# A change to a kernel

A Trainium2 kernel in raw Bass. Each change is traced through the code before it is run; then its result is given, and at the end why.

## The inputs

From the reference program:

~~~python
D_MODEL = 1024
BATCH = 1
SEQ = 512
DEPTH = 1
CTX_LEN = 256
GRID_W = 64
NORM_EPS = 1e-6
A_GROUPS = 8
A_WIDTH = 1024
A_GW = A_WIDTH // A_GROUPS
A_CHUNK = 128
B_HEADS = 8
B_HEAD_DIM = 128
B_WIDTH = B_HEADS * B_HEAD_DIM
B_CHUNK = 64
SHORT_CONV = 3
D_FF = 2816
FFN_CONV = 3
OFF_K = 0
OFF_V = OFF_K + B_WIDTH
OFF_BA = OFF_V + B_WIDTH
OFF_Q = OFF_BA + 4 * B_HEADS
OFF_Z = OFF_Q + B_WIDTH
OFF_U = OFF_Z + B_WIDTH
OFF_AV = OFF_U + A_WIDTH
OFF_GA = OFF_AV + A_WIDTH
OFF_GB = OFF_GA + D_MODEL
IN_COLS = OFF_GB + D_MODEL
STATE_COLS = OFF_Q
_first_inputs = first_inputs
_narrow_inputs = first_inputs
DEPTH_2 = 2
HEAD_DIM = 64
NA_HEADS = 8
NA_WIDTH = NA_HEADS * HEAD_DIM
WIN_R = 8
WIN_C = 16
GQA_Q_HEADS = 8
GQA_KV_HEADS = 2
GQA_GROUP = GQA_Q_HEADS // GQA_KV_HEADS
GQA_WIDTH = GQA_Q_HEADS * HEAD_DIM
GQA_KV_WIDTH = GQA_KV_HEADS * HEAD_DIM
Q_BLOCK = 128
ROPE_THETA = 10000.0
ROT_AXIS = HEAD_DIM // 2
EPS = 1e-6
KV_COLS = 2 * NA_WIDTH + 2 * GQA_KV_WIDTH
def setup_inputs(seed=0):
    out = dict(first_inputs(seed))
    for name, value in second_inputs(seed + 1).items():
        if name != "x":
            out[name + "_2"] = value
    return out
def setup_inputs(seed=0):
    import zlib
    import numpy as np
    out = dict(_drawn_inputs(seed))
    spreads = {}
    factors = {'ctx_2': 8.0,
     'b_ada_2': 8.0,
     'norm_g_2': 8.0,
     'q_norm_a_2': 8.0,
     'k_norm_a_2': 8.0,
     'q_norm_b_2': 8.0,
     'k_norm_b_2': 8.0,
     'rpb_2': 8.0}
    for name, (base, spread) in spreads.items():
        noise = np.random.default_rng([zlib.crc32(name.encode()), seed]).standard_normal(out[name].shape)
        drawn = base * np.exp(spread * noise) if base else spread * noise
        out[name] = jnp.asarray(drawn.astype(out[name].dtype))
    for name, factor in factors.items():
        out[name] = (out[name] * factor).astype(out[name].dtype)
    return out
~~~

## The kernel

This version passes the check below. Parts that the changes do not touch are left out, as marked.

~~~python
from contextlib import ExitStack
import concourse.bass as bass
import numpy as np
from concourse import mybir
F32 = mybir.dt.float32
ACT = mybir.ActivationFunctionType
ALU = mybir.AluOpType
AX_X = mybir.AxisListType.X
P = 128
D = 1024
KT = D // P
SEQ, CTX = 512, 256
TOK = SEQ + CTX
# ... lines 14 to 19 left out
FT = FF // P
# ... lines 21 to 35 left out
START = {"G": 2, "u": 4, "xo": 4, "xd": 4, "b2_z": 4, "b2_xo": 8}
STREAMED = (0, 1, 2, 4)
SUMS = {0: KT + 1, 1: 2 * KT + 2, 2: 3 * KT + 5, 4: 4 * KT + 6}
# ... lines 39 to 63 left out
def down_at(p, c):
    return N_UP + 3 * p + c
MOD_RING = 4
B_GATE1, B_NORM2, B_ADA, B_ALL = 0, 8, 32, 80
VEC = {}
_n = 0
for _name, _w in (("cond", 16), ("cond2", 16), ("norm1", 8), ("norm2", 8), ("final", 8), ("b_mod", 48),
                  ("b_ada", 48), ("norm_2", 16), ("conv", 72), ("onorm", 1), ("fconv", 66), ("fbias", 22),
# ... lines 72 to 87 left out
def build(nc, a_stream, a_vecs, a_ident, a_con1, a_con2, a_x, a_ctx, a_ctx2, a_wba, a_lnrows, a_ws, a_bs, a_bias,
          a_mods, a_conds, a_out):
    ctx = ExitStack()
    with ctx:
# ... lines 92 to 95 left out
        def s(name):
            if name not in sems:
                sems[name] = ctx.enter_context(nc.semaphore(name))
            return sems[name]
# ... lines 100 to 121 left out
        X = keep.take(KT, TOK)
        H = keep.take(KT, TOK)
        modT = keep.take(48, 2)
        adaT = keep.take(48, 2)
        gmod = keep.take(KT, 2)
# ... lines 127 to 129 left out
        sqb = keep.take(2, TOK)
# ... lines 131 to 193 left out
        HT = fp.take(4, 4, HALF)
        WS = fp.take(4, 4 * P)
# ... lines 196 to 203 left out
        plain_sum = xp.take(SEQ)
        thirds = [*(arena[:, cf_at + n * 3 * HALF:cf_at + (n + 1) * 3 * HALF] for n in range(2)),
                  joins[:, 8 * HALF:11 * HALF], rest]
        GT = [[HT[:, n] for n in range(4)],
              [H[:, 4 * j:4 * j + 4, HALF * c:HALF * c + HALF] for j in range(2) for c in range(2)],
              [thirds[n].rearrange("p (k c) -> p k c", k=3) for n in (0, 1, 2, 3)]]
        plain_root = sqb[:, 0, 0:SEQ]
        ctx_sq = flat2(mring)[:, 0:KT * CTX].rearrange("p (k n) -> p k n", k=KT)
# ... lines 212 to 242 left out
        def vec(name, j=0, n=1):
            return vecs[:, VEC[name] + j:VEC[name] + j + n]
# ... lines 245 to 281 left out
        def biased(p, q):
# ... lines 283 to 312 left out
        def _(sp):
# ... lines 314 to 320 left out
            sp.dma_start(a_out, X[:, :, 0:SEQ]).then_inc(s("stored"), 16)
# ... lines 322 to 329 left out
        def _(pe):
# ... lines 331 to 343 left out
            def norm_sums(n, banks, wide):
                if n in STREAMED:
                    pe.wait_ge(s("sqsum"), SUMS[n])
                    m = mm(psum[:, banks[0], 0:SEQ], ones, sqb[:, 1, 0:SEQ])
                    if wide:
                        m = mm(psum[:, banks[1], 0:CTX], ones, sqb[:, 1, SEQ:TOK])
                    m.then_inc(s("nsum"), 1)
            def ctx_norm_sum(count):
                pe.wait_ge(s("sqsum"), count)
                mm(psum[:, 1, 0:CTX], ones, sqb[:, 1, SEQ:TOK]).then_inc(s("nsum"), 1)
# ... lines 354 to 370 left out
            def seven_products(n, banks, w1, w2, sums, kt, b, bt, input_sums, before=None, ready=None, second=None):
                x, y, z = banks
                a11, a12 = w1[:, 0:kt * P], w1[:, kt * P:2 * kt * P]
                part(x, a11, b[0][0], kt, True, False, ready).then_inc(s("seven"), 1)
                if before is not None:
                    before()
                    pe.wait_ge(s("join"), 3 * n - 1)
                pe.wait_ge(s(input_sums[0]), input_sums[1])
                pe.wait_ge(s("wsum"), 4 * n + 1)
                part(z, sums[:, 0], bt[0], kt, True, False).then_inc(s("seven"), 1)
                part(y, a12, b[1][0], kt, True, True, None if ready is None else (ready[0], ready[1] + kt))\
                    .then_inc(s("seven"), 1)
                if second is not None:
                    second()
                pe.wait_ge(s("wsum"), 4 * n + 2)
# ... lines 386 to 388 left out
                part(x, sums[:, 1], bt[1], kt, False, False).then_inc(s("seven"), 1)
                pe.wait_ge(s("wsum"), 4 * n + 3)
                pe.wait_ge(s("snap"), 3 * n + 2)
                part(z, sums[:, 3], b[1][1], kt, False, True).then_inc(s("seven"), 1)
                pe.wait_ge(s("wsum"), 4 * n + 4)
                pe.wait_ge(s("snap"), 3 * n + 3)
                part(x, sums[:, 2], bt[2], kt, False, False).then_inc(s("seven"), 1)
            def last_product(n, x, w2, kt, bt, slots, input_sums=None):
                if input_sums is not None:
                    pe.wait_ge(s("hsum"), input_sums)
                pe.wait_ge(s("join"), 3 * n + 3)
                part(x, w2[:, kt * P:2 * kt * P], bt[3], kt, False, True).then_inc(s("used"), slots)
# ... lines 401 to 472 left out
            for i in range(HEADS):
# ... lines 474 to 503 left out
                for l in range(LEVELS):
# ... lines 505 to 516 left out
                    if l == 0:
                        if i:
                            steps(T_HEAD + 2, range(KT - 1, KT), 6, 7, i)
                        continue
# ... lines 521 to 572 left out
                for n in range(CH):
                    if n:
                        for d in range(2):
                            c = walk(d)[n]
                            pe.wait_ge(s("S"), 10 * i + 2 * (n - 1) + d + 1)
                            mm(psum[:, 2 + 2 * d, 0:P], kT[:, coff(c):coff(c) + P], S[:, d, n, :]).then_inc(s("X"), 1)
# ... lines 579 to 650 left out
            def half_sum(h):
                pe.wait_ge(s("sqsum"), SUMS[1] + h)
                mm(psum[:, 4 + h, 0:CTX], ones, sqb[:, 1, halves[h]]).then_inc(s("nsum"), 1)
            for j in range(KT):
                pe.wait_ge(s("xo"), j - 3 + 4)
                if j < KT - 1:
                    product(T_OUT + j, MG, 4 + j % 4, None, ready=None if j else ("mg", FREE))
                    continue
# ... lines 659 to 678 left out
            def up_pair(n, x, t, i=None, before=True):
# ... lines 680 to 682 left out
                seven_products(n, (4 + x, 6, 7), weights(pe, t, i, 4), weights(pe, t + 1, i, 4), WS, 4, H4, HTq,
# ... lines 684 to 687 left out
                for j in range(2):
                    up_pair(2 * i + 1 + j, 1 - j, T_UP + 4 + 2 * j, i)
            last_product(N_UP - 1, 4, weights(pe, T_UP + 2 * FT - 1), 4, HTq, 2)
            for p in range(4):
                d = 4 * (p % 2)
                if p == 1:
                    pe.wait_ge(s("G"), FT + 2)
                elif p >= 2:
                    pe.wait_ge(s("xd"), 2 * (p - 1) + 4)
                if p == 2:
                    pe.wait_ge(s("nln"), ROOTS["2c"])
                at = {n: psum[:, d + b, HALF * c:HALF * c + HALF]
                      for n, b, c in ((1, 0, 0), (2, 0, 1), (3, 1, 0), (5, 1, 1), (6, 2, 0), (4, 2, 1), (7, 3, 0))}
                for c, kt in enumerate(DOWN_K):
                    n, t = down_at(p, c), T_DOWN + 6 * p + 2 * c
                    w1, w2 = weights(pe, t), weights(pe, t + 1)
                    Gq = quarters(down_rows(c), kt, HALF)
                    def add_part(to, w, moving):
                        for k in range(kt):
                            m = mm(at[to], w[:, k * P:(k + 1) * P], moving[:, k, :], to in (1, 3, 6, 7) and not c and not k,
                                   c == 2 and k == kt - 1)
                        return m
                    if c == 2:
                        pe.wait_ge(s("G"), FT + 2)
                    add_part(1, w1[:, 0:kt * P], Gq[0][0]).then_inc(s("seven"), 1)
                    add_part(2, w1[:, kt * P:2 * kt * P], Gq[1][0]).then_inc(s("seven"), 1)
                    pe.wait_ge(s("wsum"), 4 * n + 3)
                    add_part(3, WS[:, 3], Gq[1][1]).then_inc(s("seven"), 1)
# ... lines 716 to 727 stand in the diff
            def attention(l):
                us, g = units(l), unit_base(l)
                def scores(u):
                    p, q, b = us[u]
                    if (p, q, b) == (PAIRS, 0, 0):
                        pe.wait_ge(s("b2_rd"), 10 * l + 10)
                    free = u - 2 if p < PAIRS else u - 1
                    if free > 0:
                        pe.wait_ge(s("at_ptx"), tx_before(l, free))
                        pe.wait_ge(s("at_ptc"), g + free)
                    out = score_banks(l, u)
                    def part(a, at, to, lo, hi):
                        K = KA[half(a), p, lo:hi] if p < PAIRS else KB[half(a), lo:hi]
                        return mm(out[:, to:to + hi - lo], ATT[half(a), p, at:at + P], K)
                    if q:
                        for b2 in range(CC):
                            for a in range(2):
                                m = part(a, SEQ + b2 * P, SEQ * a + CTX * b2, SEQ, TOK)
                                if b2:
                                    m.then_inc(s("at_sc"), 1)
                    elif p < PAIRS:
                        for a in range(2):
                            part(a, b * P, SEQ * a, NEAR_AT[b], NEAR_AT[b] + NEAR)
                        for a in range(2):
                            part(a, b * P, SEQ * a + NEAR, SEQ, TOK).then_inc(s("at_sc"), 1)
                    else:
                        part(0, b * P, 0, 0, SEQ)
                        part(1, b * P, SEQ + CTX, SEQ, TOK).then_inc(s("at_s1c"), 1)
                        part(1, b * P, 2 * SEQ, 0, SEQ).then_inc(s("at_sc"), 1)
# ... lines 757 to 772 left out
                def values(u):
                    p, q, b = us[u]
                    near = biased(p, q)
# ... lines 776 to 819 left out
            for l in range(2):
# ... lines 821 to 832 left out
                for k in range(KT):
                    m = near_values(k, range(XC, CH), NORMED["4c" if l else "2c"])
                    if k == 2:
                        pe.wait_ge(s("sqsum"), SUMS[4] + 1 if l else SUMS[2])
                        mm(psum[:, 0, :], ones, sqb[:, 1, 0:SEQ]).then_inc(s("nsum"), 1)
# ... lines 838 to 858 left out
                if l == 0:
                    pe.wait_ge(s("sq"), PRODUCTS[2] + 2 * KT)
                    mm(psum[:, 0, :], ones, plain_sum).then_inc(s("nsum"), 1)
# ... lines 862 to 885 left out
                pe.wait_ge(s("join"), 3 * n + 2)
# ... lines 887 to 920 left out
                def ends(n, w2, kt, bt, slots, input_sums=None):
                    return lambda: last_product(n, banks[n % 2][0], w2, kt, bt, slots, input_sums)
# ... lines 923 to 958 left out
                if l == 0:
# ... lines 960 to 972 left out
                    for k in range(KT):
                        m = mm(psum[:, slot2(3)[0], 0:SEQ], w[:, k * P:(k + 1) * P], MG2[:, k, 0:SEQ],
                               k == 0, k == KT - 1)
                        if k == 2:
                            ctx_norm_sum(SUMS[4])
# ... lines 978 to 981 left out
        def _(act):
            for name in (
                "u", "b2_hrn", "b2_tg",
            ):
                act.nop().then_inc(s(name), START.get(name, FREE))
            f = act.activation
            def norm_root(n, parts, eps=vec("eps"), to=rnorm):
# ... lines 989 to 1003 left out
            act.dma_start(X[:, :, 0:SEQ], a_x).then_inc(s("x_in"), 16)
            act.dma_start(X[:, :, SEQ:TOK], a_ctx).then_inc(s("x_in"), 16)
            act.wait_ge(s("vecs"), 16)
            f(flat(gt[:, 2])[:, 0:16], vec("cond", 0, 16), ACT.Tanh, scale=0.5).then_inc(s("condt"), 1)
            act.wait_ge(s("x_in"), 32)
            for k in range(KT):
                if k >= 2:
                    act.wait_ge(s("sqsum"), k)
                f(first_sq[:, k % 2, :], X[:, k, :], ACT.Square).then_inc(s("nsq"), 1)
# ... lines 1013 to 1023 left out
            f(vec("alog", 0, 16), vec("alog", 0, 16), ACT.Exp).then_inc(s("gab"), 1)
# ... lines 1025 to 1049 left out
            def out_root(i):
                act.wait_ge(s("osum"), i + 1)
                f(orn, psum[:, 5, :], ACT.Ln, scale=1.0 / P, bias=vec("eps")).then_inc(s("orn"), 1)
                act.wait_ge(s("orn"), 2 * i + 1)
                f(orn, orn, ACT.Exp, scale=-0.5, bias=vec("eps", 3)).then_inc(s("orn"), 1)
            centre(0, 0, cbk, 0, 1, 0)
            k_squares(0)
            for i in range(HEADS):
                act.wait_ge(s("ssum"), 2 * i + 1)
                f(sqk[:, 0:SEQ], psum[:, 0, :], ACT.Ln, bias=vec("eps", 1))
                f(sqk[:, SEQ:TOK], psum[:, 1, 0:CTX], ACT.Ln, bias=vec("eps", 1)).then_inc(s("ln"), 1)
# ... lines 1061 to 1074 left out
                f(sqq, psum[:, 4, :], ACT.Ln, bias=vec("eps", 1)).then_inc(s("ln"), 1)
                act.wait_ge(s("ln"), 2 * i + 2)
                f(sqq, sqq, ACT.Exp, scale=-0.5, bias=vec("eps", 2)).then_inc(s("rn"), 1)
# ... lines 1078 to 1119 left out
            act.dma_start(X[:, :, SEQ:TOK], a_ctx2).then_inc(s("b2load"), 16)
# ... lines 1121 to 1138 left out
            f(vst[:, 3, :], vst[:, 2, :], ACT.Ln, scale=1.0 / D, bias=vec("eps")).then_inc(s("vvar"), 1)
# ... lines 1140 to 1156 left out
            f(cf[:, 0, :], psum[:, 0, :], ACT.Identity, scale=vec("fconv", FT), bias=vec("fbias")).then_inc(s("fc"), 1)
            act.wait_ge(s("ft"), 2)
            f(gl[:, 0, :], cf[:, 0, :], ACT.Gelu_apprx_tanh).then_inc(s("fg"), 1)
            def snapshots(n, banks, snaps, w, after=True, ended=None, second=None):
                x, _, z = banks
                if after:
                    act.wait_ge(s("join"), 3 * n - 1)
                act.wait_ge(s("seven"), 6 * n + 1)
                f(snaps[0][:, 0:w], psum[:, x, 0:w], ACT.Copy).then_inc(s("snap"), 1)
                if ended is not None:
                    ended()
                act.wait_ge(s("seven"), 6 * n + 2)
                f(snaps[1][:, 0:w], psum[:, z, 0:w], ACT.Copy).then_inc(s("snap"), 1)
                if second is not None:
                    second()
                act.wait_ge(s("seven"), 6 * n + 4)
                f(snaps[2][:, 0:w], psum[:, x, 0:w], ACT.Copy).then_inc(s("snap"), 1)
            def up_tile(n, x, after=True):
                snapshots(n, (4 + x, 6, 7), snaps1, HALF, after)
                act.wait_ge(s("join"), 3 * n + 2)
                f(cf[:, x, :], up_a, ACT.Identity, scale=vecd("fconv", FT + 1 + n),
                  bias=vecd("fbias", 1 + n)).then_inc(s("fc"), 1)
                act.wait_ge(s("ft"), 2 * n + 4)
                f(gl[:, x, :], cf[:, x, :], ACT.Gelu_apprx_tanh).then_inc(s("fg"), 1)
            up_tile(0, 0, False)
            with act.Fori(0, (N_UP - 1) // 2) as i:
                act.preload_act_table_set("gelu_apprx_tanh_and_others")
                for j in range(2):
                    up_tile(2 * i + 1 + j, 1 - j)
            def first_snapshot(p):
# ... lines 1187 to 1196 stand in the diff
            first_snapshot(2)
            first_snapshot(3)
            act.wait_ge(s("xd"), 8 + 4)
            act.dma_start(con2, a_con2).then_inc(s("b2load"), 16)
            norm_root(2, ((0, SEQ, 0),), eps=vec("eps", 5))
            def head_square(l, j, block_):
                w = TOK if l == 0 or j in CTX_HEADS else SEQ
                if QK_FIRST[l] <= j < 12 and j % 2 == 0:
                    act.wait_ge(s("join"), 3 * qk_at(l, (j - QK_FIRST[l]) // 2) + 2)
                else:
                    act.wait_ge(s("b2_raw"), 13 * l + j + 1 + FREE)
                if j >= 2:
                    act.wait_ge(s("b2_hsum"), 13 * l + j - 1)
                f(hsq[:, j % 2, None, 0:w], block_[..., 0:w], ACT.Square).then_inc(s("b2_hsq"), 1)
            def head_root(l, j):
                both = l == 0 or j in CTX_HEADS
                w = TOK if both else SEQ
                act.wait_ge(s("b2_hsum"), 13 * l + j + 1)
                act.wait_ge(s("b2_qk"), 13 * l + max(j - 1, 0) + FREE)
                m = f(hrn[:, j % 2, 0:SEQ], psum[:, 4, :], ACT.Ln, scale=1.0 / HD, bias=vec("eps"))
                if both:
                    m = f(hrn[:, j % 2, SEQ:TOK], psum[:, 5, 0:CTX], ACT.Ln, scale=1.0 / HD, bias=vec("eps"))
                m.then_inc(s("b2_hrn"), 1)
                act.wait_ge(s("b2_hrn"), 13 * l + j + 1 + FREE)
                f(hrn[:, j % 2, 0:w], hrn[:, j % 2, 0:w], ACT.Exp, scale=-0.5,
                  bias=0.0).then_inc(s("b2_hex"), 1)
            def attention(l):
                us, g = units(l), unit_base(l)
# ... lines 1225 to 1258 left out
            for l in range(2):
# ... lines 1260 to 1263 left out
                if l:
                    norm_root("4c", ((SEQ, TOK, 1),))
                    norm_shift(NORMED["4c"], ((SEQ, TOK, 1),), adaT[:, 24:32, :])
                    norm_root(4, ((0, SEQ, 0),))
                norm_shift(NORMED[4 if l else 2], ((0, SEQ, 0),), adaT[:, 24 * l:24 * l + 8, :])
# ... lines 1269 to 1306 left out
                for j in range(4):
# ... lines 1308 to 1311 left out
                    act.wait_ge(s("join"), 3 * n + 2)
                    f(KA[:, 2, 0:2 * w], KA[:, 0, 0:2 * w], ACT.Tanh, scale=0.5).then_inc(s("zt"), 1)
                    act.wait_ge(s("join"), 3 * n + 3)
# ... lines 1315 to 1318 left out
                for m in range(4):
                    n = pair_at(l, N_MERGE) + 4 * m
                    for q in range(2):
                        snapshots(n + q, banks[(n + q) % 2], snaps2, w, True, ended)
                        act.wait_ge(s("join"), 3 * (n + q) + 2)
                        f(KA[:, 2 * q, 0:2 * w], KA[:, 2 * q, 0:2 * w], ACT.Tanh, scale=0.5).then_inc(s("b2_tg"), 1)
                        act.wait_ge(s("join"), 3 * (n + q) + 3)
# ... lines 1326 to 1336 left out
        def _(dve):
            for name in (
                "ob", "mb", "ma", "mg", "xo", "G", "xd", "b2_qk",
                "b2_z", "b2_mm", "b2_mg", "b2_xo", "b2_raw",
            ):
                dve.nop().then_inc(s(name), START.get(name, FREE))
            tt, ts, stt = dve.tensor_tensor, dve.tensor_scalar, dve.scalar_tensor_tensor
            def bc2(v, n):
                return v[:, :, None].to_broadcast([P, n, 2])
            def gain_times_scale(n, gain, scale):
                stt(gmod, scale, 1.0, bc2(gain, KT), ALU.add, ALU.mult).then_inc(s("gmod"), 1)
                dve.wait_ge(s("gmod"), n + 1)
            def squares_begin(n):
                if n:
                    dve.wait_ge(s("rnorm"), ROOTS[{1: 0, 2: "1b", 4: 3}[n]])
                dve.memset(sqb[:, 1, :], 0.0).then_inc(s("sqsum"), 1)
            def squares_add(n, k, w):
                at = SUMS[n] - KT
                xk = X[:, bass.ds(k, 1), 0:w]
                dve.wait_ge(s("sqsum"), k + at)
                tt(sqb[:, 0:1, 0:w], xk, xk, ALU.mult).then_inc(s("sq"), 1)
                dve.wait_ge(s("sq"), k + PRODUCTS[n] + 1)
                tt(sqb[:, 1:2, 0:w], sqb[:, 1:2, 0:w], sqb[:, 0:1, 0:w], ALU.add).then_inc(s("sqsum"), 1)
            def squares_twice(k):
                at, done = SUMS[2] - KT, PRODUCTS[2]
                xk, x2, gain = X[:, bass.ds(k, 1), 0:SEQ], sqb[:, 0, 0:SEQ], fgain[:, bass.ds(k, 1)]
                dve.wait_ge(s("sqsum"), k + at)
# ... lines 1364 to 1366 left out
                stt(sqb[:, 1, 0:SEQ], x2, gain, sqb[:, 1, 0:SEQ], ALU.mult, ALU.add).then_inc(s("sqsum"), 1)
                tt(plain_sum, plain_sum, x2, ALU.add).then_inc(s("sq"), 1)
            def norm_scale(n, parts, ks=range(KT)):
                dve.wait_ge(s("rnorm"), ROOTS[n])
                for k in ks:
                    for (a, b, j) in parts:
                        h, x, r = H[:, k, a:b], X[:, k, a:b], rnorm[:, a:b]
# ... lines 1374 to 1376 left out
                        m = stt(h, x, gmod[:, k, j:j + 1], r, ALU.mult, ALU.mult)
# ... lines 1378 to 1384 left out
            stt(cnd, flat(gt[:, 2])[:, 0:16].rearrange("p (k c) -> p k c", c=2), 1.0,
                vec("cond", 0, 16).rearrange("p (k c) -> p k c", c=2), ALU.add, ALU.mult).then_inc(s("cond"), 1)
            dve.wait_ge(s("cond"), 1)
            ts(cnd, cnd, 0.5, None, ALU.mult).then_inc(s("cond"), 1)
            squares_begin(0)
            for k in range(KT):
                dve.wait_ge(s("nsq"), k + 1)
                dve.wait_ge(s("sqsum"), k + 1)
                tt(sqb[:, 1, :], sqb[:, 1, :], first_sq[:, k % 2, :], ALU.add).then_inc(s("sqsum"), 1)
# ... lines 1394 to 1396 left out
            tt(modT[:, 0:16, :].rearrange("p (j q) c -> p j q c", q=4),
               psum[:, 4, 0:32].rearrange("p (q j c) -> p j q c", q=4, c=2),
               vec("b_mod", 0, 16).rearrange("p (j q) -> p j q", q=4)[:, :, :, None].to_broadcast([P, 4, 4, 2]), ALU.add)\
                .then_inc(s("pre_mod"), 1)
            dve.wait_ge(s("pre_mod"), 1)
            gain_times_scale(0, vec("norm1", 0, 8), modT[:, 8:16, :])
# ... lines 1403 to 1408 left out
            tt(gt[:, 4], ba[:, :, 16:32], vec("dtb", 0, 16)[:, None, :].to_broadcast([P, CH, 16]), ALU.add)\
# ... lines 1410 to 1421 left out
            stt(gt[:, 9], gt[:, 7], 1.0, gt[:, 6], ALU.is_equal, ALU.mult).then_inc(s("gs"), 1)
# ... lines 1423 to 1425 left out
            stt(gt[:, 10], gt[:, 4], 0.0, gt[:, 10], ALU.max, ALU.add).then_inc(s("gs"), 1)
            dve.wait_ge(s("gs"), 8)
            stt(gt[:, 0], gt[:, 10], -1.0, vec("alog", 0, 16)[:, None, :].to_broadcast([P, CH, 16]),
# ... lines 1429 to 1446 left out
            def outer_taps(i, j, cb, bank, cbank, at, vj):
                w0, w2 = vecd("conv", 8 * vj + i), vecd("conv", 48 + 8 * vj + i)
# ... lines 1449 to 1452 left out
                for p, c, n in parts:
                    stt(c[:, 1:n], p[:, 0:n - 1], w0, c[:, 1:n], ALU.mult, ALU.add).then_inc(s("tap"), 1)
                dve.wait_ge(s("tap"), 5 * i + at + len(parts))
                for p, c, n in parts:
                    m = stt(c[:, 0:n - 1], p[:, 1:n], w2, c[:, 0:n - 1], ALU.mult, ALU.add)
                m.then_inc(s("conv"), 1)
            def silu(i, j, dst, src):
                dve.wait_ge(s("tanh"), 4 * i + j + 1)
                stt(dst, dst, 1.0, src, ALU.add, ALU.mult).then_inc(s("silu"), 1)
            def normed_output(i):
# ... lines 1463 to 1466 left out
                stt(OB[:, bass.ds(i, 1), :], oo[:, None, :], vec("onorm"), z2[:, None, :], ALU.mult, ALU.mult)\
# ... lines 1468 to 1470 left out
            for i in range(HEADS):
# ... lines 1472 to 1508 left out
                for l in range(LEVELS):
                    for g in range(3):
# ... lines 1511 to 1513 left out
                        if l == 0:
# ... lines 1515 to 1517 left out
                            continue
# ... lines 1519 to 1553 left out
                for n in range(CH):
                    if n:
                        for d in range(2):
                            c = walk(d)[n]
                            dve.wait_ge(s("X"), 10 * i + 2 * (n - 1) + d + 1)
                            stt(Y[:, d, :], psum[:, 2 + 2 * d, 0:P], sc[:, 2, c, d:d + 1], vtok[:, c, :],
                                ALU.mult, ALU.add).then_inc(s("Y"), 1)
                    if n < CH - 1:
                        for d in range(2):
# ... lines 1563 to 1565 left out
                            if n:
                                dve.wait_ge(s("S"), 10 * i + 2 * (n - 1) + d + 1)
                                stt(S[:, d, n + 1, :], S[:, d, n, :], eR[:, d, end:end + 1], psum[:, 2 + 2 * d, P:2 * P],
# ... lines 1569 to 1576 left out
            def mod_block(b, dst, conds, i=None, per=0):
# ... lines 1578 to 1582 left out
                for x, c in conds:
                    m = stt(mjunk[:, b % 2, :] if x < len(conds) - 1 else slot, slot, 0.5, cb[:, c, :],
                            ALU.mult, ALU.mult, accum_out=dst(x))
                m.then_inc(s("mod_used"), 1)
            def add_bias(n_blocks, dst, name, at, n, w):
                dve.wait_ge(s("mod_used"), n_blocks)
                tt(dst[:, at:at + n, 0:w], dst[:, at:at + n, 0:w], vec(name, at, n)[:, :, None].to_broadcast([P, n, w]),
                   ALU.add).then_inc(s("biased"), 1)
            dve.wait_ge(s("condt"), 2)
            stt(flat2(cb), flat2(cbt), 1.0, flat2(cb), ALU.add, ALU.mult).then_inc(s("cond"), 1)
# ... lines 1593 to 1607 left out
            modf, adaf = modT.rearrange("p k c -> p (k c)"), adaT.rearrange("p k c -> p (k c)")
            for g in range(8):
# ... lines 1610 to 1613 left out
                stt(gated, psum[:, 4 + g % 2, :], 1.0, bsr[:, g, None, :].to_broadcast([P, XC, P]), ALU.mult, ALU.add)\
# ... lines 1615 to 1619 left out
            with dve.Fori(0, 2) as i:
                for j in range(4):
                    dve.wait_ge(s("gate_tanh"), 8 * i + 2 * j + 1)
                    dve.wait_ge(s("mg"), 4 * i + j + FREE)
                    stt(mB, tB, 1.0, psum[:, 0, :], ALU.add, ALU.mult).then_inc(s("mb"), 1)
                    dve.wait_ge(s("gate_tanh"), 8 * i + 2 * j + 2)
                    dve.wait_ge(s("used"), T_MERGE + 16 * i + 4 * j + 4)
                    stt(mA, tA, 1.0, psum[:, 2, :], ALU.add, ALU.mult).then_inc(s("ma"), 1)
# ... lines 1628 to 1632 left out
            add_bias(B_NORM2, modT, "b_mod", 16, 8, 1)
            add_bias(B_ADA, modT, "b_mod", 24, 24, 1)
            dve.wait_ge(s("biased"), 1)
            ts(gate, modT[:, 16:24, :], 0.5, None, ALU.mult).then_inc(s("gate"), 1)
            dve.wait_ge(s("gate"), 1)
            dve.wait_ge(s("biased"), 2)
            gatef = gate.rearrange("p k c -> p (k c)")
            squares_begin(1)
            gain_times_scale(1, vec("norm2", 0, 8), modT[:, 32:40, :])
            for k in range(KT - 1):
                dve.wait_ge(s("used"), T_OUT + k + 1)
                stt(X[:, k, 0:SEQ], psum[:, 4 + k % 4, :], gatef[:, 2 * k:2 * k + 1], X[:, k, 0:SEQ],
# ... lines 1645 to 1647 left out
            def last_half(h):
                k, a, b = KT - 1, CTX * h, CTX * h + CTX
                stt(X[:, k, a:b], psum[:, 2 if h else 7, a:b], gatef[:, 2 * k:2 * k + 1], X[:, k, a:b],
                    ALU.mult, ALU.add).then_inc(s("xo"), 1)
                dve.wait_ge(s("xo"), k + 1 + h + 4)
                dve.wait_ge(s("sqsum"), SUMS[1] + h - 1)
                tt(sqb[:, 0, a:b], X[:, k, a:b], X[:, k, a:b], ALU.mult).then_inc(s("sq"), 1)
                dve.wait_ge(s("sq"), KT + h)
                tt(sqb[:, 1, a:b], sqb[:, 1, a:b], sqb[:, 0, a:b], ALU.add).then_inc(s("sqsum"), 1)
# ... lines 1657 to 1663 left out
            def outer_up(n, x, a):
                w0, w2 = vecd("fconv", n), vecd("fconv", 2 * FT + n)
# ... lines 1666 to 1668 left out
                stt(c[:, :, 1:GRID_W], a[:, :, 0:GRID_W - 1], w0, c[:, :, 1:GRID_W], ALU.mult, ALU.add)\
                    .then_inc(s("ft"), 1)
                dve.wait_ge(s("ft"), 2 * n + 1)
                stt(c[:, :, 0:GRID_W - 1], a[:, :, 1:GRID_W], w2, c[:, :, 0:GRID_W - 1], ALU.mult, ALU.add)\
# ... lines 1673 to 1683 left out
            def join_first(n, y, snaps, to, w):
                dve.wait_ge(s("seven"), 6 * n + 3)
                dve.wait_ge(s("snap"), 3 * n + 1)
                tt(to, psum[:, y, 0:w], snaps[0][:, 0:w], ALU.add).then_inc(s("join"), 1)
            def join_second(n, z, snaps, to, w):
                dve.wait_ge(s("seven"), 6 * n + 5)
                dve.wait_ge(s("snap"), 3 * n + 3)
                tt(to, psum[:, z, 0:w], snaps[2][:, 0:w], ALU.add).then_inc(s("join"), 1)
            def join_fourth(n, x, snaps, to, w):
                dve.wait_ge(s("seven"), 6 * n + 6)
                tt(to, psum[:, x, 0:w], snaps[1][:, 0:w], ALU.add).then_inc(s("join"), 1)
# ... lines 1695 to 1705 left out
            def up_tile(n, x, m, i=None, last=False):
                dve.wait_ge(s("ft"), 2 * n + 2)
                join_first(n, 6, snaps1, up_a[:, 0:HALF], HALF)
                join_second(n, 7, snaps1, up_a[:, HALF:SEQ], HALF)
                dve.wait_ge(s("G"), n + 3)
                join_fourth(n, 4 + x, snaps1, up_b, HALF)
                if last:
                    first_input_sum(down_rows(0), 4, HALF, GT[0])
                    dve.wait_ge(s("used"), T_UP + 2 * n + 4)
                    other_input_sums(down_rows(0), 4, HALF, GT[0], 4)
                outer_up(n + 1, x, up_a)
                dve.wait_ge(s("fg"), n + 2)
                tt(G[:, bass.ds(n + 1, 1), HALF:SEQ], gl[:, x:x + 1, HALF:SEQ], up_b[:, None, :], ALU.mult)
                dve.wait_ge(s("used"), T_UP + 2 * n + 4)
                tt(G[:, bass.ds(n + 1, 1), 0:HALF], gl[:, x:x + 1, 0:HALF], psum[:, 4 + x:5 + x, 0:HALF], ALU.mult)\
                    .then_inc(s("G"), 1)
                if last:
                    return
                for b in range(2):
                    mod_block(B_ADA + m + b, lambda x: adaf[:, bass.ds(2 * (2 * n + 2 + b) + x, 1)],
                              ((0, 1), (1, 2)), i, 4)
            up_tile(0, 0, 2)
            with dve.Fori(0, (N_UP - 3) // 2) as i:
                for j in range(2):
                    up_tile(2 * i + 1 + j, 1 - j, 4 + 2 * j, i)
            up_tile(N_UP - 2, 1, 4, (N_UP - 3) // 2)
            up_tile(N_UP - 1, 0, 6, (N_UP - 3) // 2, True)
            def late_mod(b):
                mod_block(B_ADA + b, lambda x: adaf[:, 2 * b + x:2 * b + x + 1], ((0, 1), (1, 2)))
# ... lines 1735 to 1763 stand in the diff
                    dve.wait_ge(s("xd"), 2 * p + 4)
                dve.wait_ge(s("seven"), 6 * n + 2)
                dve.wait_ge(s("snap"), done + 9)
                tt(down_a[:, 0:HALF], psum[:, d, HALF:SEQ], snap_d, ALU.add).then_inc(s("join"), 1)
                dve.wait_ge(s("seven"), 6 * n + 5)
                tt(u2, psum[:, d + 2, 0:HALF], snap_d, ALU.add).then_inc(s("join"), 1)
                dve.wait_ge(s("join"), done + 2)
                tt(u4, psum[:, d + 1, HALF:SEQ], u2, ALU.add).then_inc(s("join"), 1)
                dve.wait_ge(s("join"), done + 3)
                tt(down_a[:, HALF:SEQ], psum[:, d + 1, 0:HALF], u4, ALU.add).then_inc(s("join"), 1)
                dve.wait_ge(s("seven"), 6 * n + 6)
# ... lines 1775 to 1788 stand in the diff
                if p == 1:
                    dve.wait_ge(s("gmod"), 4)
                    norm_scale("2c", ((SEQ, TOK, 1),))
            def last_norm(k):
                if k == 0:
                    dve.wait_ge(s("rnorm"), ROOTS[3])
                stt(X[:, k, 0:SEQ], X[:, k, 0:SEQ], vec("final", k), plain_root, ALU.mult, ALU.mult).then_inc(s("xf"), 1)
            def head_raw(l, n, dst, bank, ctx_bank):
                dve.wait_ge(s("used"), T_B2 + L_ALL * l + L_QK + n + 1)
                dve.tensor_copy(dst[..., 0:SEQ], psum[:, bank:bank + 1, :])
                dve.tensor_copy(dst[..., SEQ:TOK], psum[:, ctx_bank:ctx_bank + 1, 0:CTX]).then_inc(s("b2_raw"), 1)
            def head_scale(l, n, dst):
                w = TOK if l == 0 or n in CTX_HEADS else SEQ
                dve.wait_ge(s("b2_hex"), 13 * l + n + 1)
                if QK_FIRST[l] <= n < 12 and n % 2 == 0:
                    dve.wait_ge(s("join"), 3 * qk_at(l, (n - QK_FIRST[l]) // 2) + 2)
                else:
                    dve.wait_ge(s("b2_raw"), 13 * l + n + 1 + FREE)
                stt(dst[..., 0:w], dst[..., 0:w], vec("qk_gain", 4 * l + (n // 4 if n < 12 else 3)),
                    hrn[:, n % 2, None, 0:w], ALU.mult, ALU.mult).then_inc(s("b2_qk"), 1)
            def attention(l):
                us, g = units(l), unit_base(l)
                def maxima(u):
                    p, q, b = us[u]
                    o = stat(u, 0)
                    x = score_banks(l, u)
                    dve.wait_ge(s("at_sc"), 2 * (g + u) + 2)
                    if q:
                        dve.tensor_reduce(st[:, 0, o:o + 4], x[:, 0:2 * SEQ].rearrange("p (n c) -> p n c", n=4),
                                          AX_X, ALU.min).then_inc(s("at_mx"), 2)
                        return
                    if p >= PAIRS:
                        dve.tensor_reduce(st[:, 0, o:o + 2], x.rearrange("p (a c) -> p a c", a=2),
                                          AX_X, ALU.min).then_inc(s("at_mx"), 2)
# ... lines 1823 to 1825 left out
                    dve.tensor_reduce(st[:, 3, o:o + 2], x.rearrange("p (a c) -> p a c", a=2)[:, :, NEAR:SEQ],
                                      AX_X, ALU.min).then_inc(s("at_mc"), 1)
# ... lines 1828 to 1843 left out
                def to_att(u):
# ... lines 1845 to 1847 left out
                    stt(ATT[:, p, at:at + w], psum[:, 6, 0:w], 0.5, rsum[:, 0:w], ALU.mult, ALU.mult)\
# ... lines 1849 to 1857 left out
            for l in range(2):
# ... lines 1859 to 1863 left out
                for j in range(2):
                    g = vec("qk_gain", 4 * l + 1 + j)
# ... lines 1866 to 1921 left out
                for j in range(4):
# ... lines 1923 to 1931 left out
                    stt(KA[:, 2, 0:2 * w], KA[:, 2, 0:2 * w], 1.0, KA[:, 0, 0:2 * w], ALU.add, ALU.mult)\
# ... lines 1933 to 1935 left out
                    def ended(j=j, x=x):
                        dve.wait_ge(s("zt"), 8 * l + 2 * j + 2)
                        stt(KA[:, 3, w:2 * w], KA[:, 3, w:2 * w], 1.0, KA[:, 1, w:2 * w], ALU.add, ALU.mult)
                        stt(KA[:, 3, 0:w], KA[:, 3, 0:w], 1.0, psum[:, x, 0:w], ALU.add, ALU.mult).then_inc(s("zs"), 1)
# ... lines 1940 to 1948 left out
                for m in range(4):
# ... lines 1950 to 1970 left out
                    dve.wait_ge(s("join"), 3 * (n + 2) + 2)
                    stt(m0[:, 0:2 * w], a0[:, 0:2 * w], 1.0, m0[:, 0:2 * w], ALU.add, ALU.mult).then_inc(s("b2_mm"), 1)
                    dve.wait_ge(s("join"), 3 * (n + 2) + 3)
                    stt(m1[:, w:2 * w], a1[:, w:2 * w], 1.0, m1[:, w:2 * w], ALU.add, ALU.mult)
                    dve.wait_ge(s("used"), T0 + L_MERGE + 6 * m + 5)
                    stt(m1[:, 0:w], a1[:, 0:w], 1.0, psum[:, x, 0:w], ALU.add, ALU.mult).then_inc(s("b2_mm"), 1)
                    x, y, z = banks[(n + 1) % 2]
                    t0, t1 = sqb[:, 0], sqb[:, 1]
# ... lines 1979 to 1985 left out
                    dve.wait_ge(s("join"), 3 * (n + 3) + 2)
                    stt(b0[:, 0:2 * w], b0[:, 0:2 * w], 1.0, t0[:, 0:2 * w], ALU.add, ALU.mult).then_inc(s("b2_mm"), 1)
                    dve.wait_ge(s("b2_mm"), done + 3)
                    tt(m0[:, 0:2 * w], m0[:, 0:2 * w], b0[:, 0:2 * w], ALU.add).then_inc(s("b2_mg"), 1)
                    dve.wait_ge(s("join"), 3 * (n + 3) + 3)
                    stt(b1[:, w:2 * w], b1[:, w:2 * w], 1.0, t1[:, w:2 * w], ALU.add, ALU.mult).then_inc(s("b2_mm"), 1)
                    dve.wait_ge(s("b2_mm"), done + 4)
                    tt(m1[:, w:2 * w], m1[:, w:2 * w], b1[:, w:2 * w], ALU.add).then_inc(s("merged"), 1)
                    def ended(m=m, x=x, done=done, m1=m1, b1=b1):
                        dve.wait_ge(s("used"), T0 + L_MERGE + 6 * m + 6)
                        stt(b1[:, 0:w], b1[:, 0:w], 1.0, psum[:, x, 0:w], ALU.add, ALU.mult).then_inc(s("b2_mm"), 1)
# ... lines 1997 to 2008 left out
                ts(gate, adaT[:, 24 * l + 16:24 * l + 24, :], 0.5, None, ALU.mult).then_inc(s("gate"), 1)
# ... lines 2010 to 2012 left out
                def add_latent(k, o, a, b):
                    c0, c1 = a // ROWS, b // ROWS
                    v = grid(X[:, k, 0:SEQ])[:, :, c0:c1]
                    return stt(v, o.rearrange("p (c r) -> p r c", r=ROWS), gatef[:, 2 * k:2 * k + 1], v, ALU.mult, ALU.add)
                def add_context(k, o):
                    v = X[:, k, SEQ:TOK]
                    return stt(v, o, gatef[:, 2 * k + 1:2 * k + 2], v, ALU.mult, ALU.add)
                def last_squares(n, a, b):
                    dve.wait_ge(s("b2_xo"), 2 * (KT - 1) + n + 8)
                    dve.wait_ge(s("sqsum"), SUMS[4] + n - 2)
                    tt(sqb[:, 0, a:b], X[:, KT - 1, a:b], X[:, KT - 1, a:b], ALU.mult).then_inc(s("sq"), 1)
                    dve.wait_ge(s("sq"), PRODUCTS[4] + KT - 1 + n)
                    tt(sqb[:, 1, a:b], sqb[:, 1, a:b], sqb[:, 0, a:b], ALU.add).then_inc(s("sqsum"), 1)
# ... lines 2026 to 2028 left out
                if l == 0:
                    dve.wait_ge(s("xf"), KT)
                    squares_begin(4)
                    gain_times_scale(4, vec("norm_2", 8, 8), adaT[:, 32:40, :])
                o0, o1 = KA[:, 0], KA[:, 1]
                for j in range(4 - (l == 0)):
# ... lines 2035 to 2040 left out
                    dve.wait_ge(s("join"), 3 * n + 2)
# ... lines 2042 to 2046 left out
                    dve.wait_ge(s("join"), 3 * n + 3)
# ... lines 2048 to 2068 left out
        def _(pool):
# ... lines 2070 to 2123 left out
            def weight_sums(n, w1, w2, kt, to, after=True):
                a11, a12, a21, a22 = (w[:, kt * P * c:kt * P * c + kt * P] for w in (w1, w2) for c in range(2))
                sums = [to[:, v, 0:kt * P] for v in range(4)]
                if after:
                    pool.wait_ge(s("seven"), 6 * n - 4)
                add(sums[0], a21, a22, ALU.add).then_inc(s("wsum"), 1)
                pool.wait_ge(s("wsum"), 4 * n + 1)
                if after:
                    pool.wait_ge(s("seven"), 6 * n - 2)
                add(sums[1], sums[0], a11, ALU.subtract).then_inc(s("wsum"), 1)
                pool.wait_ge(s("wsum"), 4 * n + 2)
                if after:
                    pool.wait_ge(s("seven"), 6 * n - 1)
                add(sums[3], a12, sums[1], ALU.subtract).then_inc(s("wsum"), 1)
                if after:
                    pool.wait_ge(s("seven"), 6 * n)
                add(sums[2], a11, a21, ALU.subtract).then_inc(s("wsum"), 1)
            def down_sums(n, w1, w2, kt):
                a11, a12, a21, a22 = (w[:, kt * P * c:kt * P * c + kt * P] for w in (w1, w2) for c in range(2))
                sums = [WS[:, v, 0:kt * P] for v in range(4)]
                pool.wait_ge(s("seven"), 6 * n - 2)
                add(sums[0], a21, a22, ALU.add).then_inc(s("wsum"), 1)
                pool.wait_ge(s("wsum"), 4 * n + 1)
                pool.wait_ge(s("seven"), 6 * n - 1)
                add(sums[1], sums[0], a11, ALU.subtract).then_inc(s("wsum"), 1)
                pool.wait_ge(s("wsum"), 4 * n + 2)
                add(sums[3], a12, sums[1], ALU.subtract).then_inc(s("wsum"), 1)
                pool.wait_ge(s("seven"), 6 * n)
                add(sums[2], a11, a21, ALU.subtract).then_inc(s("wsum"), 1)
            def up_sums(n, t, m, i=None, after=True):
                weight_sums(n, weights(pool, t, i, 4), weights(pool, t + 1, i, 4), 4, WS, after)
                for b in range(2):
                    load_mod(B_ADA + 2 * n + 2 + b, (m + b) % MOD_RING)
            for b in range(2):
                load_mod(B_ADA + b, b)
            up_sums(0, T_UP + 2, 2, after=False)
            with pool.Fori(0, (N_UP - 1) // 2) as i:
                for j in range(2):
                    up_sums(2 * i + 1 + j, T_UP + 4 + 2 * j, 2 * j, i)
            for p in range(4):
                for c, kt in enumerate(DOWN_K):
                    t = T_DOWN + 6 * p + 2 * c
                    if p or c:
                        down_sums(down_at(p, c), weights(pool, t), weights(pool, t + 1), kt)
# ... lines 2168 to 2174 stand in the diff
                w, T0 = half_of(l), T_B2 + L_ALL * l
                hq, to = quarters(H, 4, w), sums_of(HT2, 4, w)
                pool.wait_ge(s("H"), NORMED[4 if l else 2] + KT)
                add(to[0], hq[0][1], hq[0][0], ALU.subtract).then_inc(s("xsum"), 1)
                add(to[2], hq[1][1], hq[0][1], ALU.subtract).then_inc(s("xsum"), 1)
                pool.wait_ge(s("xsum"), 4 * l + 2)
                add(to[1], to[2], hq[0][0], ALU.add).then_inc(s("xsum"), 1)
                pool.wait_ge(s("xsum"), 4 * l + 3)
                add(to[3], hq[1][0], to[1], ALU.subtract).then_inc(s("xsum"), 1)
                def load_tables(p):
                    for a in range(2):
                        pool.dma_start(table[:, 2 * (p % 2) + a, :], a_bias[l, 2 * p + a])\
                            .then_inc(s(f"at_table{p % 2}"), 16)
                def negate_tables(p):
                    pool.wait_ge(s(f"at_table{p % 2}"), 32 * (p // 2 + 1) + 32 * (PAIRS // 2) * l)
                    t = flat(table[:, 2 * (p % 2):2 * (p % 2) + 2, :])
                    pool.tensor_scalar(t, t, -1.0, None, ALU.mult).then_inc(s("at_neg"), 1)
                def qk_sums(p):
                    t = T0 + L_QK + QK_FIRST[l] + 2 * p
                    weight_sums(qk_at(l, p), weights(pool, t), weights(pool, t + 1), 4, WSq)
                if l == 0:
                    qk_sums(0)
                pool.wait_ge(s("b2_va"), CH * l + CH)
                pool.dma_start(VAs[0:HP], VAt[HP:P, 0:3, :]).then_inc(s("at_vs"), 16)
                pool.dma_start(VAs[HP:P], VAt[0:HP, 1:4, :]).then_inc(s("at_vs"), 16)
                if l:
                    qk_sums(0)
                qk_sums(1)
# ... lines 2203 to 2267 left out
def pack_mods(a):
    return np.concatenate([a["w_mod"][0][:, 2048:], a["w_ada_2"][0], a["w_ada_2"][1]], axis=1).T.reshape(B_ALL, P, D)
# ... lines 2270 to 2327 left out
def pack_vecs(a):
# ... lines 2329 to 2331 left out
    parts = {
        "cond": pair(a["c"], a["c_ctx"]), "cond2": pair(a["c_2"], a["c_ctx_2"]),
        "norm1": cols(a["norm1_g"][0]), "norm2": cols(a["norm2_g"][0]), "final": cols(a["final_g"]),
        "b_mod": cols(a["b_mod"][0]), "b_ada": cols(a["b_ada_2"]), "norm_2": cols(a["norm_g_2"]),
# ... lines 2336 to 2364 left out
~~~

## The check

Each version is built for the chip and then run in the instruction-level simulator with its race detector on. The run must end, and the outputs must be finite and agree with the reference within bounds. A version can fail by a data race, a semaphore race, a deadlock, NaN or inf, wrong values, a read of memory that it has not written, or a refusal by the build. The simulator fills memory that was never written with NaN and refuses most reads of bytes that still belong to an earlier tile.

## Change 1, to the kernel above

~~~diff
--- before.py
+++ after.py
@@ -716,12 +716,15 @@
                     pe.wait_ge(s("hsum"), 4 + 4 * c + 1)
                     add_part(5, WS[:, 0], GT[c][0]).then_inc(s("seven"), 1)
                     pe.wait_ge(s("hsum"), 4 + 4 * c + 4)
+                    pe.wait_ge(s("wsum"), 4 * n + 4)
+                    if c == 2 and p < 3:
+                        add_part(4, w2[:, kt * P:2 * kt * P], GT[c][3]).then_inc(s("used"), 2)
                     add_part(6, WS[:, 1], GT[c][1]).then_inc(s("seven"), 1)
-                    pe.wait_ge(s("wsum"), 4 * n + 4)
                     add_part(7, WS[:, 2], GT[c][2]).then_inc(s("seven"), 1)
-                    if c == 2:
-                        pe.wait_ge(s("join"), 3 * down_at(p, 0) + 2)
-                    add_part(4, w2[:, kt * P:2 * kt * P], GT[c][3]).then_inc(s("used"), 2)
+                    if c < 2 or p == 3:
+                        if c == 2:
+                            pe.wait_ge(s("join"), 3 * down_at(p, 0) + 2)
+                        add_part(4, w2[:, kt * P:2 * kt * P], GT[c][3]).then_inc(s("used"), 2)
                     if p == 1 and c == 1:
                         pe.wait_ge(s("xd"), 2 + 4)
                         ctx_norm_sum(SUMS[2] - KT)
@@ -1187,10 +1190,10 @@
                 act.wait_ge(s("join"), 3 * down_at(p, 0))
                 act.wait_ge(s("seven"), 6 * down_at(p, 2) + 2)
                 f(snap_d, psum[:, 4 * (p % 2), 0:HALF], ACT.Copy).then_inc(s("snap"), 9)
+            first_snapshot(0)
             act.wait_ge(s("b2load"), 16)
             act.wait_ge(s("biased"), 3)
             f(ctx_sq, X[:, :, SEQ:TOK], ACT.Square).then_inc(s("nsq"), 1)
-            first_snapshot(0)
             norm_root("2c", ((SEQ, TOK, 1),))
             first_snapshot(1)
             norm_shift(NORMED["2c"], ((SEQ, TOK, 1),), adaT[:, 0:8, :])
@@ -1735,29 +1738,21 @@
             def part_sums(c):
                 first_input_sum(down_rows(c), DOWN_K[c], HALF, GT[c])
                 other_input_sums(down_rows(c), DOWN_K[c], HALF, GT[c], 4 + 4 * c)
+            part_sums(1)
             late_mod(42)
             late_mod(43)
-            part_sums(1)
-            late_mod(44)
             dve.wait_ge(s("G"), FT + 2)
             part_sums(2)
-            for b in range(45, 48):
-                late_mod(b)
-            add_bias(B_ALL, adaT, "b_ada", 0, 48, 2)
+            late_mod(44)
             dve.tensor_copy(gate, modT[:, 40:48, :]).then_inc(s("gate"), 1)
             dve.wait_ge(s("gate"), 2)
             tt(fgain, vec("final", 0, 8), vec("final", 0, 8), ALU.mult).then_inc(s("gate"), 1)
             dve.wait_ge(s("gate"), 3)
             ts(fgain, fgain, EPS, None, ALU.add).then_inc(s("gate"), 1)
-            gain_times_scale(2, vec("norm_2", 0, 8), adaT[:, 8:16, :])
-            tt(gmod[:, :, 0:1], gmod[:, :, 0:1], vec("final", 0, 8)[:, :, None], ALU.mult).then_inc(s("gmod"), 1)
-            squares_begin(2)
-            dve.memset(plain_sum, 0.0)
-            dve.wait_ge(s("nsq"), KT + 1)
-            dve.wait_ge(s("sqsum"), SUMS[2] - KT - 1)
-            dve.tensor_reduce(sqb[:, 1, SEQ:TOK], ctx_sq.rearrange("p k n -> p n k"), AX_X, ALU.add)\
-                .then_inc(s("sqsum"), 1)
             dve.wait_ge(s("gate"), 4)
+            def add_down(k, o):
+                stt(X[:, k, 0:SEQ], o, gatef[:, 2 * k:2 * k + 1], X[:, k, 0:SEQ], ALU.mult, ALU.add)\
+                    .then_inc(s("xd"), 1)
             for p in range(4):
                 d, n, done = 4 * (p % 2), down_at(p, 2), 3 * down_at(p, 0)
                 if p:
@@ -1775,14 +1770,25 @@
                 tt(u3, psum[:, d + 3, 0:HALF], u2, ALU.add).then_inc(s("join"), 1)
                 dve.wait_ge(s("join"), done + 5)
                 tt(down_b[:, HALF:SEQ], psum[:, d + 1, HALF:SEQ], u3, ALU.add).then_inc(s("join"), 1)
-                def add_down(k, o):
-                    stt(X[:, k, 0:SEQ], o, gatef[:, 2 * k:2 * k + 1], X[:, k, 0:SEQ], ALU.mult, ALU.add)\
-                        .then_inc(s("xd"), 1)
                 add_down(2 * p, down_a)
                 dve.wait_ge(s("used"), T_DOWN + 6 * p + 6)
                 tt(down_b[:, 0:HALF], psum[:, d + 2, HALF:SEQ], u3, ALU.add).then_inc(s("join"), 3)
                 dve.wait_ge(s("join"), done + 9)
                 add_down(2 * p + 1, down_b)
+                if p == 0:
+                    for b in range(45, 48):
+                        late_mod(b)
+                    add_bias(B_ALL, adaT, "b_ada", 0, 48, 2)
+                    dve.wait_ge(s("biased"), 3)
+                    gain_times_scale(2, vec("norm_2", 0, 8), adaT[:, 8:16, :])
+                    tt(gmod[:, :, 0:1], gmod[:, :, 0:1], vec("final", 0, 8)[:, :, None], ALU.mult)\
+                        .then_inc(s("gmod"), 1)
+                    squares_begin(2)
+                    dve.memset(plain_sum, 0.0)
+                    dve.wait_ge(s("nsq"), KT + 1)
+                    dve.wait_ge(s("sqsum"), SUMS[2] - KT - 1)
+                    dve.tensor_reduce(sqb[:, 1, SEQ:TOK], ctx_sq.rearrange("p k n -> p n k"), AX_X, ALU.add)\
+                        .then_inc(s("sqsum"), 1)
                 for k in (2 * p, 2 * p + 1):
                     dve.wait_ge(s("xd"), k + 1 + 4)
                     squares_twice(k)
@@ -2168,7 +2174,7 @@
                     else:
                         weight_sums(down_at(p, c), weights(pool, t), weights(pool, t + 1), kt, WS)
                     if p == 0:
-                        for b in ((0, 1, 2), (3,), ())[c]:
+                        for b in ((0,), (1,), (2, 3))[c]:
                             load_mod(B_ADA + 2 * FT + b, b)
             for l in range(2):
                 us, g = units(l), unit_base(l)
~~~

### Trace

1. The hunks, in order.
 - PE, down loop: `wait_ge(wsum, 4n+4)` moves ahead of product 6. For c==2 and p<3, product 4 (bank d+2, right half; `used` +2) goes ahead of products 6 and 7 and loses the wait on `join`. Otherwise product 4 stays last.
 - ACT: `first_snapshot(0)` (reads bank 0, writes `snap_d`, `snap` +9) moves ahead of the waits on b2load and biased 3 and of the `ctx_sq` square.
 - DVE: `part_sums(1)` goes ahead of late_mod(42) and (43), and `part_sums(2)` ahead of late_mod(44). late_mod 45..47, `add_bias`, the gmod work, `squares_begin(2)`, the `plain_sum` memset and the context reduce move to the tail of p==0. A wait on biased 3 is added. `add_down` is defined earlier.
 - Pool: the mod loads are spread 1, 1, 2 over c = 0, 1, 2 instead of 3, 1, 0.

2. PE banks. For p=0, d=0: product 1 is in bank 0 left, 2 in bank 0 right, 3 in bank 1 left, 5 in bank 1 right, 6 in bank 2 left, 4 in bank 2 right and 7 in bank 3 left. The removed wait, join 3·down_at(p,0)+2, kept product 4 off bank d+2 while DVE ran `tt(u2, psum[:, d + 2, 0:HALF], snap_d`. Can product 4 now meet that read? DVE waits for `seven` ≥ 6n+5. The increments come from products 1, 2, 3, 5, 6, 7, so 6n+5 belongs to product 6. Product 4 is issued before it, and matmuls complete in program order, as the Trainium skill's TensorE page states. Product 4 is therefore finished. Product 7 can overlap the read, but it writes bank d+3.

3. The other reads of this group. ACT's snapshot and DVE's first join read bank d after 6n+2, and PE is then in d+1 or later. DVE reads d+1 only after join done+2 and done+3, which follow 6n+5, so products 3 and 5 are done. It reads d+3 after 6n+6. The right half of d+2 is read after `used` ≥ T_DOWN+6p+6. No unordered pair shares a bank. For p==3 the old order and its join wait both stand.

4. Accumulation bits. The start flag is set only for `to in (1,3,6,7) and not c and not k`. At c==0 the order is still 6, 7, 4: product 6 clears bank d+2, and product 4 then overwrites where the bits are clear. The swap is at c==2, where every product only adds, so both sums stay right.

5. Earlier `used`. At c==2, p<3, `used` rises while products 6 and 7 are pending. Do those still need the released weight slots? They read `WS[:, 1]` and `WS[:, 2]`. Pool reads w1 and w2 to form the sums, and its last one is wsum 4n+4, which PE now awaits before product 4. Products 1 and 2, which read w1, are earlier on PE. Nothing still reads either slot.

6. WS reuse. Pool's next sums wait on `seven` 6n-2, 6n-1 and 6n, not on `used`, so WS[1] and WS[2] stay until their own products finish. Can the earlier wsum wait lock? For wsum 4n+4, Pool needs `seven` ≥ 6n, which is the whole previous product; none of this n's increments is required. Product 4's operand GT[c][3] is covered by the wait `hsum` ≥ 4+4c+4 just above.

7. `part_sums(1)` directly after the last up tile. It writes GT[1], which is H columns 0..511. Are PE's reads of H over? The last `up_tile` (n=20) waits for used T_UP+44, the final up product, and MATMULs complete in order. Its G rows precede the last one, and `dve.wait_ge(s("G"), n + 3)` = 23 covers rows up to 20. Row 21 is covered by the retained wait G FT+2 before `part_sums(2)`. That wait also covers DVE's last read of gl, and fg covers ACT's use of cf. hsum still grows in the order c=0, 1, 2.

8. Could the late mods overwrite GT[1] or GT[2]? In the passing order mods 44..47 already ran after `part_sums(1)` and 45..47 after `part_sums(2)`, while PE reads both until p=3. `late_mod` uses the same cb and junk rows by block parity, so 42 and 43 (44 for GT[2]) touch no new junk rows. Their destinations are adaT columns, outside these buffers.

9. Pool loads. 44 at c=0, 45 at c=1, 46 and 47 at c=2 go to ring slots 0..3. The waits inside `load_mod` are left out; a ring of four needs 42 and 43 consumed before 46 and 47. DVE consumes those before its p loop, needing nothing from c=2. late_mod(44) needs only the load after Pool's first down sums, whose gates are PE up products already done. DVE reaches 45..47 after p=0's joins, and the `seven` values that Pool's c=2 loads need are those of p=0. No cycle.

10. ACT and DVE cycle. DVE p=0 needs snap done+9. ACT now does `first_snapshot(0)` before waiting on biased 3, and that snapshot needs join 3·N_UP and `seven` 6·down_at(0,2)+2. PE needs G and the hsum values of c=0,1 for that; all come before the DVE loop. DVE then runs `add_bias` (biased 3), ACT squares the context (nsq 9), and DVE's wait for KT+1 = 9 passes.

11. mring aliasing. `ctx_sq` is 8·256 = 2048 elements at the start of mring. ACT writes it only after biased 3, and `add_bias(B_ALL…)` waits for all mod_used, so slots are read by then. adaT's bias is now followed by a wait on biased 3 before `gain_times_scale`.

12. sqsum counts. After the first layer's last half: 19. `squares_begin(2)` gives 20, matching SUMS[2]-KT-1 = 29-8-1. The reduce gives 21. `squares_twice(0)` waits for 21, as does PE's `ctx_norm_sum(SUMS[2] - KT)` at p=1, c=1. That comes from DVE's p=0 tail, which waits for nothing in PE's p=1. PE's bank 1 write follows xd 6, after p=0's reads. gmod 4 is still reached before the p==1 wait.

13. ACT then waits in `norm_root("2c")` for that sum, then takes snapshot 1, needing PE p=1, c=2, which no longer waits on DVE's join. PE p=2 waits for nln "2c" and xd 6. Both arrive.

14. `snap_d` is now written while `part_sums(2)` or late_mod(44) may run. Its allocation is left out. GT[2] stays live through p=3 beside it in the passing code, so they are disjoint. cb or mjunk lying under `snap_d`, down_a/down_b or the u tiles would be a new overlap, because mods 45..47 now follow their use; no printed line shows one.

15. Weighing. The riskiest new access is product 4 in bank d+2 without the join wait. It is closed by DVE's wait for `seven` 6n+5, which product 6 raises after product 4. Wait cycles and counts all close. What remains is hidden aliasing around `snap_d` and cb. The forecast is a pass.

Verdict before the run: it passes the check (chance of passing: 83 in 100).

### Result

The version passed the check. It also gave the right result on a Trainium2 chip.

## Why change 1 passed

A near version failed with a semaphore race:

~~~text
SemaphoreRace: PE (I-6418) increments semaphore 104:used from 152 to 154 and is not ordered after SP (I-20573)'s wait for it >= 151, which can be met by PE (I-6389) (incremented it to 152) and also by this update: on hardware the wait may pass after either.
~~~

From that version to this one:

~~~diff
--- before.py
+++ after.py
@@ -717,17 +717,13 @@
                     add_part(5, WS[:, 0], GT[c][0]).then_inc(s("seven"), 1)
                     pe.wait_ge(s("hsum"), 4 + 4 * c + 4)
-                    early = c == 2 and p < 3
-                    if early:
-                        add_part(4, w2[:, kt * P:2 * kt * P], GT[c][3])
+                    pe.wait_ge(s("wsum"), 4 * n + 4)
+                    if c == 2 and p < 3:
+                        add_part(4, w2[:, kt * P:2 * kt * P], GT[c][3]).then_inc(s("used"), 2)
                     add_part(6, WS[:, 1], GT[c][1]).then_inc(s("seven"), 1)
-                    pe.wait_ge(s("wsum"), 4 * n + 4)
-                    if early:
-                        add_part(7, WS[:, 2], GT[c][2]).then_inc(s("seven"), 1)
-                        pe.nop().then_inc(s("used"), 2)
-                        continue
                     add_part(7, WS[:, 2], GT[c][2]).then_inc(s("seven"), 1)
-                    if c == 2:
-                        pe.wait_ge(s("join"), 3 * down_at(p, 0) + 2)
-                    add_part(4, w2[:, kt * P:2 * kt * P], GT[c][3]).then_inc(s("used"), 2)
+                    if c < 2 or p == 3:
+                        if c == 2:
+                            pe.wait_ge(s("join"), 3 * down_at(p, 0) + 2)
+                        add_part(4, w2[:, kt * P:2 * kt * P], GT[c][3]).then_inc(s("used"), 2)
                     if p == 1 and c == 1:
                         pe.wait_ge(s("xd"), 2 + 4)
~~~

The easiest place to break was the `used` increment at `c == 2 and p < 3`, since SP waits on `used` (that wait is left out).

Here it rides on product 4's last matmul: `add_part(4, w2[:, kt * P:2 * kt * P], GT[c][3]).then_inc(s("used"), 2)`. The Trainium skill's PSUM page says that engine-attached updates fire on completion, and its TensorE page says that MATMULs complete in order. The steps 150 to 152 and 152 to 154 therefore come in order.

The near version left product 4 without an increment and used `pe.nop().then_inc(s("used"), 2)`. The PSUM page rules that a nop waits only for earlier instructions to be dispatched. Its increment can overtake the preceding `used` matmul, so either can meet SP's wait for >= 151, as the message reports. I-6389 is likely the c == 1 matmul and I-6418 likely the nop; the message prints no opcodes.

Moving the increment ahead of products 6 and 7 also needs `pe.wait_ge(s("wsum"), 4 * n + 4)` before it: Pool has then finished reading w1 and w2, and products 6 and 7 take their weights only from WS. Bank d+2 is safe without the join wait, because DVE reads it after `seven` 6n+5, raised by product 6, which follows product 4. Leaving out the moved wsum wait was not run.

The trace in hindsight. The forecast was right. Steps 2 and 5 decided it: in-order MATMUL completion closes bank d+2, and the moved wsum wait closes the weight slots. Step 5 asked who still reads the slots but not which instruction carries the `used` increment, the point on which the near version failed; step 2's ordering rule covers the answer.

Recounted: G 20+3 = 23, used T_UP+2·20+4 = T_UP+44, sqsum 19, 20, 21 with 29-8-1 = 20, nsq 9, and `seven` 6n+5 for product 6. 

Steps 9 and 14 rested on left-out lines: the waits inside `load_mod`, and the places of `snap_d`, cb and mjunk. The simulator pass found no race there, and the chip's result was right.

To carry over. When a semaphore increment on PE is moved to release buffers earlier, check that it is attached to a matmul or a drain and not to a nop that has no wait or drain covering the matmuls before it, and that every other engine's read of those buffers is awaited before it.
